# A change to a kernel

A Trainium2 kernel in raw Bass. Each change is traced through the code before it is run; then its result is given, and at the end why.

## The inputs

From the reference program:

~~~python
D_MODEL = 1024
BATCH = 1
SEQ = 128
DEPTH = 2
DEC_BATCH = 1
DEC_SEQ = 256
PAST_LEN = 128
GRID_W = 64
A_WIDTH = D_MODEL // 4
B_WIDTH = D_MODEL // 4
C_WIDTH = D_MODEL // 2
MIX_WIDTH = A_WIDTH + B_WIDTH + C_WIDTH
N_HEADS_ATTN = 8
HEAD_DIM = C_WIDTH // N_HEADS_ATTN
POOL_WINDOWS = (2, 4, 8, 16)
N_POOL_GROUPS = 4
POOL_GROUP_C = B_WIDTH // N_POOL_GROUPS
NA_ROWS_MAX = 8
NA_COLS = 16
NA_QB = NA_COLS
NA_KB = 2 * NA_COLS
PEER_HEADS = 8
PEER_KEYS = 128
PEER_EXPERTS = PEER_KEYS * PEER_KEYS
PEER_TOPK = 16
PEER_QDIM = 256
PEER_HALF = PEER_QDIM // 2
PEER_CHUNK = 128
IN_COLS = 3 * A_WIDTH + B_WIDTH + 3 * C_WIDTH
IN_SPLITS = [A_WIDTH, 2 * A_WIDTH, 3 * A_WIDTH, 3 * A_WIDTH + B_WIDTH,
             3 * A_WIDTH + B_WIDTH + C_WIDTH, 3 * A_WIDTH + B_WIDTH + 2 * C_WIDTH]
N_MOD = 6
EPS = 1e-6
NEG_INF = -1e30
kernel_name = 'hybrid_conv_pool_natten_peer_diffusion_step'
_drawn_inputs = setup_inputs
def setup_inputs(seed: int = 0) -> dict:
    key = jax.random.key(seed)
    ks = jax.random.split(key, 21)
    nrm = jax.random.normal
    f32 = jnp.float32
    D = D_MODEL
    return {
        'x_prompt': nrm(ks[0], (BATCH, SEQ, D), f32),
        'x_sample': nrm(ks[1], (DEC_BATCH, DEC_SEQ, D), f32),
        'c': nrm(ks[2], (DEC_BATCH, D), f32),
        'cache_k': nrm(ks[3], (DEC_BATCH, DEPTH, N_HEADS_ATTN, PAST_LEN, HEAD_DIM), f32),
        'cache_v': nrm(ks[4], (DEC_BATCH, DEPTH, N_HEADS_ATTN, PAST_LEN, HEAD_DIM), f32),
        'c_ctx': nrm(ks[5], (D,), f32),
        'norm1_g': 1.0 + 0.1 * nrm(ks[6], (DEPTH, D), f32),
        'norm2_g': 1.0 + 0.1 * nrm(ks[7], (DEPTH, D), f32),
        'w_ada': nrm(ks[8], (DEPTH, D, N_MOD * D), f32) * (0.5 * D ** -0.5),
        'b_ada': 0.02 * nrm(ks[9], (DEPTH, N_MOD * D), f32),
        'w_in': nrm(ks[10], (DEPTH, D, IN_COLS), f32) * D ** -0.5,
        'conv_w': nrm(ks[11], (DEPTH, 3, A_WIDTH), f32) * 3 ** -0.5,
        'pool_w': nrm(ks[12], (DEPTH, N_POOL_GROUPS, POOL_GROUP_C, POOL_GROUP_C), f32) * POOL_GROUP_C ** -0.5,
        'pool_scale': 1.0 + 0.1 * nrm(ks[13], (DEPTH, B_WIDTH), f32),
        'rpb': 0.1 * nrm(ks[14], (DEPTH, N_HEADS_ATTN, 2 * NA_ROWS_MAX - 1, 2 * NA_COLS - 1), f32),
        'w_out': nrm(ks[15], (DEPTH, MIX_WIDTH, D), f32) * MIX_WIDTH ** -0.5,
        'peer_wq': nrm(ks[16], (DEPTH, D, PEER_HEADS * PEER_QDIM), f32) * D ** -0.5,
        'peer_subkeys': nrm(ks[17], (DEPTH, PEER_HEADS, 2, PEER_KEYS, PEER_HALF), f32) * PEER_HALF ** -0.5,
        'peer_u': nrm(ks[18], (DEPTH, PEER_EXPERTS, D), f32) * D ** -0.5,
        'peer_v': nrm(ks[19], (DEPTH, PEER_EXPERTS, D), f32) * 0.5,
        'final_g': 1.0 + 0.1 * nrm(ks[20], (D,), f32),
    }
def setup_inputs(seed=0):
    import zlib
    import numpy as np
    out = dict(_drawn_inputs(seed))
    spreads = {}
    factors = {'rpb': 7.575}
    for name, (base, spread) in spreads.items():
        noise = np.random.default_rng([zlib.crc32(name.encode()), seed]).standard_normal(out[name].shape)
        drawn = base * np.exp(spread * noise) if base else spread * noise
        out[name] = __import__('jax').numpy.asarray(drawn.astype(out[name].dtype))
    for name, factor in factors.items():
        out[name] = (out[name] * factor).astype(out[name].dtype)
    return out
~~~

## The kernel

This version passes the check below. Parts that the changes do not touch are left out, as marked.

~~~python
from contextlib import ExitStack
import numpy as np
import concourse.bass as bass
from concourse import mybir
F32 = mybir.dt.float32
F32R = mybir.dt.float32r
U32 = mybir.dt.uint32
BF16 = mybir.dt.bfloat16
ALU = mybir.AluOpType
ACT = mybir.ActivationFunctionType
AX = mybir.AxisListType
P = 128
D = 1024
KC = D // P
DEPTH = 2
TCTX, TLAT = 128, 256
T = TCTX + TLAT
TB = T // P
# ... lines 19 to 23 left out
NH, HD = 8, 64
SCALE = HD ** -0.5
GRID = 64
ROWS = TLAT // GRID
NCOLS = 16
DR, DC = 15, 31
TPW = 2 * GRID - 1
KEYS = TLAT + 128
PAD = 8
PW = T + 4 * PAD
SEG_AT = (PAD, TCTX + 3 * PAD)
PH, TOPK, NK = 8, 16, 128
HP = 2 * PH
NB = NK
G = 4
NG = NB // G
NEG = -3.0e38
ROW_ADA, ROW_G1, ROW_G2, ROW_PS, ROW_CONV, ROW_FG, NROWS = 0, 48, 56, 64, 66, 72, 80
# ... lines 42 to 50 stand in the diff
WR = 4
U_PER = NB // 2
# ... lines 53 to 58 stand in the diff
ALONE = NB - 8
ROUTE_STEPS = 15
BASE = 16512
class Signal:
    def __init__(self, nc, ctx, name, per, credit=0):
        self.sem = ctx.enter_context(nc.semaphore(name))
        self.per, self.credit = per, credit
    def at(self, l, k):
        return l * self.per + (self.credit + k)
class Chain:
    def __init__(self, eng, sig, base, per):
        self.eng, self.sem, self.base, self.per, self.n = eng, sig.sem, base, per, 0
    def then(self, ins, passed=None):
        self.n += 1
        ins.then_inc(self.sem, 1)
        self.eng.wait_ge(self.sem, self.base + self.n)
        if passed is not None:
            self.eng.sem_inc(passed.sem, 1)
    def close(self):
        assert self.n == self.per, (self.n, self.per)
def build(nc, x_prompt, x_sample, c, cache_k, cache_v, c_ctx, norm1_g, norm2_g, w_ada, b_ada, w_in, conv_w,
# ... lines 80 to 83 left out
    def at(name, shape, dtype=F32, offset=None):
        size = (2 if dtype == BF16 else 4) * int(np.prod(shape[1:]))
        if offset is None:
            offset = place[0]
            place[0] += -(-size // 32) * 32
        assert offset + size <= nc.sbuf_usable_end, (name, offset + size)
        return nc.alloc_sbuf_tensor_at(name, list(shape), dtype, offset=offset)
    cst = at("cst", [P, C_FLIP])
    x = at("x", [P, KC, T])
    h = at("h", [P, KC, T])
# ... lines 94 to 104 stand in the diff
    branch = at("branch", [P, 6, T])
    pool_in = at("pool_in", [P, 2, PW])
    pool_s = at("pool_s", [P, 2, PW])
# ... lines 108 to 111 left out
    kT = at("kT", [P, 4, T])
    vN = at("vN", [P, TB, CW])
    y = at("y", [P, KC, T])
    k_out = at("k_out", [P, CW])
    cK = at("cK", [P, CW])
    cV = at("cV", [P, CW])
    cKT = at("cKT", [P, 4, P])
# ... lines 119 to 125 stand in the diff
    place[0] = arena
    h_hi = at("h_hi", [P, KC, T], F32R)
    h_lo = at("h_lo", [P, KC, T], F32R)
    u_hi = at("u_hi", [P, 2, KC, P], F32R)
    u_lo = at("u_lo", [P, 2, KC, P], F32R)
# ... lines 131 to 162 left out
    ps = ctx.enter_context(nc.psum_tensor([P, 8, 512], F32))
    tab_dram = nc.dram_tensor("bias_scratch", (NH * DR, TPW), F32)
    gate_dram = nc.dram_tensor("gate_scratch", (NK, P, T), F32).ap()
    act_dram = nc.dram_tensor("act_scratch", (NB, P, T), F32).ap()
    ident = cst[:, C_ID:C_ID + P]
    flip = mix_cst[:, 0:P]
# ... lines 169 to 173 left out
    def S(name, per, credit=0):
        return Signal(nc, ctx, name, per, credit)
# ... lines 176 to 178 left out
    xi_evac = S("xi_evac", 0)
    c_tr = S("c_tr", 0)
    silu_rdy = S("silu_rdy", 0)
    zero_rdy = S("zero_rdy", 0)
    vec_ld = S("vec_ld", 16 * 6)
    vec_tr = S("vec_tr", 1, credit=1)
    vec_rdy = S("vec_rdy", 1)
    w_ld = [S(f"w_ld{i}", 16 * FILLS) for i in range(WR)]
# ... lines 187 to 201 stand in the diff
    kc_evac = S("kc_evac", 1)
    kv_st = S("kv_st", 32)
    cache_ld = S("cache_ld", 32)
# ... lines 205 to 215 left out
    pool_mm = S("pool_mm", 1)
    branch_rdy = S("branch_rdy", 1)
    NU = 3 * NH
# ... lines 219 to 225 stand in the diff
    o_mm = S("o_mm", NU)
    o_evac = S("o_evac", NU, credit=2)
    xo_mm = S("xo_mm", KC)
    xo_evac = S("xo_evac", KC, credit=2)
    pq_mm = S("pq_mm", HP)
    pq_evac = S("pq_evac", HP, credit=2)
    sk_mm = S("sk_mm", 4)
    sk_evac = S("sk_evac", 4)
# ... lines 234 to 264 left out
    vhi_rdy = S("vhi_rdy", NV)
    vlo_rdy = S("vlo_rdy", NV, credit=4 * G)
    v_mm = S("v_mm", NV, credit=4)
# ... lines 268 to 274 stand in the diff
    dve_passed = S("dve_passed", 0)
    pool_passed = S("pool_passed", 0)
    pe_passed = S("pe_passed", 0)
    sp_passed = S("sp_passed", 0)
# ... lines 279 to 287 stand in the diff
                unit_step(i, n, False)
        for n in range(4 * G):
            unit_step(NG // 2 - 1, n, True)
    @block.sync
    def _(sp):
        sp.sem_inc(g_st.sem, g_st.credit)
        sp.dma_start(cst[:], consts[:, 0:C_FLIP]).then_inc(const_ld.sem, 16)
        for tb, src in ((0, x_prompt[0]), (1, x_sample[0, 0:P]), (2, x_sample[0, P:2 * P])):
            sp.dma_start(x_nat[:, tb], src).then_inc(x_ld.sem, 16)
        sp.dma_start(c_nat[0:KC], c_ctx.rearrange("(k p) -> k p", p=P)).then_inc(const_ld.sem, 16)
        sp.dma_start(c_nat[KC:16], c[0].rearrange("(k p) -> k p", p=P)).then_inc(const_ld.sem, 16)
        with sp.Fori(0, DEPTH) as l:
            sp.wait_ge(vec_tr.sem, vec_tr.at(l, 0))
            for row, n, src in ((ROW_ADA, 48, b_ada), (ROW_G1, 8, norm1_g), (ROW_G2, 8, norm2_g),
                                (ROW_PS, 2, pool_scale)):
                sp.dma_start(vec_nat[row:row + n], src[l].rearrange("(k p) -> k p", p=P)) \
                  .then_inc(vec_ld.sem, 16)
            sp.dma_start(vec_nat[ROW_CONV:ROW_CONV + 6], conv_w[l].rearrange("w (k p) -> (w k) p", p=P)) \
              .then_inc(vec_ld.sem, 16)
# ... lines 307 to 314 stand in the diff
                        dst = wring[:, n % WR]
                if n >= W_SK0:
                    tile = peer_subkeys[l].rearrange("h q k d -> k (h q) d")[:, (n - W_SK0) * 8:
                                                                             (n - W_SK0 + 1) * 8]
                    dst = wring[:, n % WR].rearrange("p k n -> p (k n)")[:, 0:8 * P] \
                        .rearrange("p (s d) -> p s d", s=8)
                if n < WR:
                    sp.wait_ge(vlo_rdy.sem, vlo_rdy.at(l, G * (n + 1 - WR)))
                else:
                    sp.wait_ge(w_used.sem, w_used.at(l, n + 1 - WR))
                sp.dma_start(dst, tile).then_inc(w_ld[n % WR].sem, 16)
            def load_u(n, slot):
                sp.dma_start(wring[:, slot].rearrange("p k n -> p (k n)").rearrange("p (b d) -> p b d", b=2),
                             peer_u[l, bass.ds(n * (2 * P), 2 * P)].rearrange("(b p) d -> p b d", b=2)) \
                  .then_inc(w_ld[slot].sem, 16)
            def store_gates(tb, piece):
                keys = slice(piece * (NK // PIECES), (piece + 1) * (NK // PIECES))
                sp.dma_start(gate_dram[keys, :, bass.ds(tb * P, P)].rearrange("a b t -> b a t"), g_all[:, keys]) \
                  .then_inc(g_st.sem, 16)
            for n in range(WR):
                sp.wait_ge(w_used.sem, w_used.at(l, W_PER + n + 1 - WR))
                load_u(n, n)
            def more_u(i, gates_of=None, piece=0):
                for s in range(WR):
                    sp.wait_ge(ut_mm.sem, ut_mm.at(l, 0) + (i * (4 * WR) + 4 * (s + 1 - WR)))
# ... lines 340 to 355 left out
            def load_v(g, half, slot):
                sp.dma_start(wring[:, slot].rearrange("p k n -> p (k n)").rearrange("p (b d) -> p b d", b=G),
                             peer_v[l, bass.ds(g * (G * P), G * P), half * 512:(half + 1) * 512]
                             .rearrange("(b p) d -> p b d", b=G)).then_inc(w_ld[slot].sem, 16)
            sp.wait_ge(g_st.sem, g_st.at(l, 16 * PIECES * TB))
            sp.wait_ge(act_st.sem, act_st.at(l, 16 * 2 * G))
            sp.sem_inc(sp_passed.sem, 1)
            load_ga(0, 0)
            load_ga(1, 1)
            for n in range(WR):
                sp.wait_ge(ut_mm.sem, ut_mm.at(l, 2 * NB + 4 * (n + 1 - WR)))
                load_v(n // 2, n % 2, n)
            sp.wait_ge(act_st.sem, act_st.at(l, 16 * NB))
            sp.sem_inc(sp_passed.sem, 1)
            def group_loads(g, n, ga=True):
# ... lines 371 to 373 left out
                for half in range(2):
                    slot = 2 * n + half
                    sp.wait_ge(vlo_rdy.sem, l * NV + (g * (2 * G) + (G * (half - 3) + vlo_rdy.credit)))
# ... lines 377 to 380 left out
        for tb, dst in ((0, y_prompt[0]), (1, y_sample[0, 0:P]), (2, y_sample[0, P:2 * P])):
            sp.wait_ge(fo_evac.sem, 2 * (tb + 1))
            sp.dma_start(dst, y_nat[:, tb]).then_inc(y_st.sem, 16)
        sp.wait_ge(y_st.sem, 16 * TB)
# ... lines 385 to 393 stand in the diff
            pool.wait_ge(xi_evac.sem, 2 * TB)
# ... lines 395 to 400 stand in the diff
            pool.dma_start(bias_tab[0:NH * DR, GRID - NCOLS:GRID - NCOLS + DC],
                           rpb[l].rearrange("h r c -> (h r) c")).then_inc(tab_ld.sem, 16)
            for g in range(4):
                half = slice((g % 2) * 64, (g % 2) * 64 + 64)
                pool.dma_start(pool_blk[half, g // 2, half], pool_w[l, g]).then_inc(poolw_ld.sem, 16)
# ... lines 406 to 410 left out
            pool.sem_inc(pool_passed.sem, 1)
            pool.dma_start(tab_dram.ap(), bias_tab[0:NH * DR, :]).then_inc(tab_st.sem, 16)
            pool.wait_ge(tab_st.sem, tab_st.at(l, 16))
            pool.sem_inc(pool_passed.sem, 1)
            for r in range(ROWS):
                for hd in range(NH):
                    src = bass.AP(tab_dram, (hd * DR + 7 - r) * TPW, [[1, GRID], [TPW, ROWS], [1, GRID]])
                    dst = bias[(r % 2) * GRID:(r % 2 + 1) * GRID, r // 2, hd].rearrange(
                        "p (a b) -> p a b", a=ROWS)
                    pool.dma_start(dst, src).then_inc(bias_ld.sem, 16)
            pool.wait_ge(bias_ld.sem, bias_ld.at(l, 16 * ROWS * NH))
            pool.sem_inc(pool_passed.sem, 1)
            pool.wait_ge(mix_ld.sem, mix_ld.at(l, 16))
            pool.sem_inc(pool_passed.sem, 1)
            nc.gpsimd.tensor_tensor(bias_v, bias_v, colmask.unsqueeze(1).to_broadcast([P, 2 * NH * ROWS, GRID]),
                                    ALU.add).then_inc(bias_rdy.sem, 1)
            pool.wait_ge(pj_evac.sem, pj_evac.at(l, 22))
            pool.sem_inc(pool_passed.sem, 1)
# ... lines 429 to 431 left out
            pool.sem_inc(pool_passed.sem, 1)
# ... lines 433 to 435 left out
            pool.sem_inc(pool_passed.sem, 1)
            def store_acts(first, last):
                with pool.Fori(first // 2, last // 2) as i:
                    for b in range(2):
                        pool.wait_ge(gelu_rdy.sem, l * NB + (i * 2 + (b + 1 + gelu_rdy.credit)))
                        pool.sem_inc(pool_passed.sem, 1)
                        pool.dma_start(act_dram[i * 2 + b], act_h[:, b]).then_inc(act_st.sem, 16)
                        pool.wait_ge(act_st.sem, (l * NB + (i * 2 + (b + 1))) * 16)
                        pool.sem_inc(act_free.sem, 1)
            store_acts(0, ALONE)
            pool.wait_ge(g_st.sem, g_st.at(l, 16 * PIECES * TB))
            pool.sem_inc(pool_passed.sem, 1)
            nc.gpsimd.memset(acc[:], 0.0).then_inc(acc_zero.sem, 1)
            store_acts(ALONE, NB)
    @block.tensor
# ... lines 451 to 461 stand in the diff
        for n in range(2 * TB):
            tb, half = divmod(n, 2)
            for k in range(4):
                src = x_nat[:, tb, (half * 4 + k) * P:(half * 4 + k + 1) * P]
                last = nc.tensor.transpose(ps[:, n, k * P:(k + 1) * P], src, ident)
            last.then_inc(xi_mm.sem, 1)
        with pe.Fori(0, DEPTH) as l:
            pe.wait_ge(vec_ld.sem, vec_ld.at(l, 16 * 6))
# ... lines 470 to 501 stand in the diff
                    m = 16 + (n - W_IN0 - 8) * TB + tb
                    pe.wait_ge(pj_evac.sem, pj_evac.at(l, m - 1))
                    for k in range(KC):
                        last = nc.tensor.matmul(ps[:, m % 2, 0:WCOLS], h[:, k, tb * P:(tb + 1) * P], w[:, k],
                                                start=(k == 0), stop=(k == KC - 1))
                    last.then_inc(pj_mm.sem, 1)
                pe.wait_ge(pj_mm.sem, pj_mm.at(l, m + 1))
                pe.sem_inc(w_used.sem, 1)
            pe.wait_ge(pj_evac.sem, pj_evac.at(l, 16))
# ... lines 511 to 515 left out
            pe.wait_ge(mods_rdy.sem, mods_rdy.at(l, 1))
# ... lines 517 to 520 left out
            pe.wait_ge(vec_rdy.sem, vec_rdy.at(l, 1))
# ... lines 522 to 525 left out
            pe.wait_ge(pj_evac.sem, pj_evac.at(l, 22))
            pe.wait_ge(ck_evac.sem, ck_evac.at(l, 1))
            pe.wait_ge(kc_evac.sem, kc_evac.at(l, 1))
            pe.wait_ge(branch_rdy.sem, branch_rdy.at(l, 1))
            def scores(n):
# ... lines 531 to 557 stand in the diff
                    head, b, blocks, _ = unit(m)
                    pair = slice((head // 2) * P, (head // 2 + 1) * P)
                    values = [vN[:, 0, pair]] if b == 0 else [vN[:, 1, pair], vN[:, 2, pair], cV[:, pair]]
# ... lines 561 to 574 stand in the diff
                for k in range(4):
                    at_ = ((n % 2) * 4 + k) * P
                    last = nc.tensor.transpose(ps[:, (2, 3, 4, 7)[n], k * P:(k + 1) * P], w[:, at_:at_ + P], ident)
                last.then_inc(sk_mm.sem, 1)
                if n % 2:
                    pe.wait_ge(sk_mm.sem, sk_mm.at(l, n + 1))
                    pe.sem_inc(w_used.sem, 1)
# ... lines 582 to 590 left out
            pe.wait_ge(pq_evac.sem, pq_evac.at(l, HP))
# ... lines 592 to 594 left out
            def hidden_step(jb, s, transpose=True):
                J = l * NB + (jb * 8 + s)
                if transpose:
                    slot, b = ((s + 1) // 2) % WR, (s + 1) % 2
                    if b == 0:
                        pe.wait_ge(w_ld[slot].sem, (l * FILLS + (jb + (W_PER // WR + (s + 1) // 8 + 1))) * 16)
                    rows = wring[:, slot].rearrange("p k n -> p (k n)")
                    for hh in range(2):
                        pe.wait_ge(ulo_rdy.sem, 2 * J + (hh + 3))
                        for k in range(4):
                            at_ = b * D + (4 * hh + k) * P
# ... lines 606 to 642 left out
            def unit_step(i, n, last_units):
                M = l * NV + (i * (4 * G) + n)
                group, half, b = n // (2 * G), (n // G) % 2, n % G
                bank = 3 * half
                pe.wait_ge(vlo_rdy.sem, M + (1 + vlo_rdy.credit))
# ... lines 648 to 650 left out
                if b == 0:
                    pe.wait_ge(ac_evac.sem, l * (2 * NG) + (i * 4 + (2 * group + half + 1)))
                for tb in range(TB):
                    cols = slice(tb * P, (tb + 1) * P)
# ... lines 655 to 660 left out
            pe.sem_inc(pe_passed.sem, 1)
            output_units(pe, unit_step)
            for k in range(KC):
                pe.wait_ge(ac_evac.sem, ac_evac.at(l, 2 * NG))
                pe.wait_ge(xa_evac.sem, xa_evac.at(l, k - 1))
                for tb in range(TB):
# ... lines 667 to 674 stand in the diff
            for k in range(4):
                last = nc.tensor.transpose(ps[:, bank, k * P:(k + 1) * P], h[:, half * 4 + k, tb * P:(tb + 1) * P],
                                           ident)
            last.then_inc(fo_mm.sem, 1)
    @block.scalar
# ... lines 680 to 715 stand in the diff
                src = ps[:, m % 2, 0:T]
                if m < 6:
                    last = nc.scalar.copy(branch[:, m], src)
# ... lines 719 to 731 left out
                last.then_inc(pj_evac.sem, 1)
            act.wait_ge(kc_mm.sem, kc_mm.at(l, 1))
            nc.scalar.copy(k_out[:], ps[:, 5]).then_inc(kc_evac.sem, 1)
            act.wait_ge(ck_mm.sem, ck_mm.at(l, 1))
            nc.scalar.copy(cKT[:].rearrange("p k m -> p (k m)"), ps[:, 6]).then_inc(ck_evac.sem, 1)
            for n in range(NU + 2):
# ... lines 738 to 746 stand in the diff
                    act.wait_ge(t_mm.sem, t_mm.at(l, m + 1))
                    if m >= 2:
                        act.wait_ge(o_mm.sem, o_mm.at(l, m - 1))
                    nc.scalar.copy(prT[:, m % 2].rearrange("p k q -> p (k q)")[:, 0:cols],
                                   ps[:, 2 + m % 2, 0:cols]).then_inc(t_evac.sem, 1)
                if n >= 2:
                    m = n - 2
# ... lines 754 to 765 stand in the diff
                nc.scalar.copy(pq[:, m], ps[:, m % 2, 0:T]).then_inc(pq_evac.sem, 1)
            for n in range(4):
                act.wait_ge(sk_mm.sem, sk_mm.at(l, n + 1))
                nc.scalar.copy(skT[:, 4 * n:4 * n + 4].rearrange("p s k -> p (s k)"), ps[:, (2, 3, 4, 7)[n]]) \
# ... lines 770 to 776 left out
            def hidden_step(jb, s, transpose=True, gelu=True):
                J = l * NB + (jb * 8 + s)
                if gelu:
                    p = (s - 1) % 2
                    act.wait_ge(h_mm.sem, J + h_mm.credit)
# ... lines 782 to 784 left out
                if transpose:
                    for hh in range(2):
                        act.wait_ge(ut_mm.sem, 2 * J + (hh + 3))
                        act.wait_ge(h_mm.sem, J + h_mm.credit)
# ... lines 789 to 820 left out
            def v_hi_step(i, n, lap=0):
# ... lines 822 to 824 left out
                act.wait_ge(w_ld[tile].sem, (l * FILLS + (i + ((W_PER + U_PER) // WR + 1 + lap))) * 16)
# ... lines 826 to 828 left out
            def w_hi_step(B, at_, p):
                act.wait_ge(w32_rdy.sem, l * NB + (B + 1))
                nc.scalar.copy(w_hi[:, at_], w32[:, p]).then_inc(whi_rdy.sem, 1)
# ... lines 832 to 838 left out
            def unit_step(i, n, last_units):
                if not (last_units and n >= 4 * G - 2):
                    v_hi_step(i, n + 2, (n + 2) // (4 * G))
                if n % 2 == 0 and not (last_units and n >= 2 * G):
# ... lines 843 to 849 stand in the diff
            bank = (0, 1, 2, 3, 4, 6)[n]
            act.wait_ge(fo_mm.sem, n + 1)
            nc.scalar.copy(y_nat[:, tb, half * 512:(half + 1) * 512], ps[:, bank]).then_inc(fo_evac.sem, 1)
    @block.vector
    def _(dve):
        for sig in (xo_evac, ulo_rdy, vlo_rdy, ac_evac, xa_evac):
            dve.sem_inc(sig.sem, sig.credit)
        V = nc.vector
        def norm(N):
            ch = Chain(dve, norm_ch, N * 5, 5)
            var, std, r = norm_t[:, 0], norm_t[:, 1], norm_t[:, 2]
            dve.wait_ge(sum_mm.sem, N + 1)
            V.tensor_scalar(var, ps[:, 5, 0:T], 1.0 / D, EPS, ALU.mult, ALU.add).then_inc(var_rdy.sem, 1)
            dve.wait_ge(std_rdy.sem, N + 1)
            ch.then(V.reciprocal(r, std))
            ch.then(V.tensor_tensor(std, r, r, ALU.mult))
            ch.then(V.tensor_tensor(std, std, var, ALU.mult))
# ... lines 867 to 873 stand in the diff
                                              mods[:, gate_row + k, v:v + 1], x[:, k, seg_cols(v)],
                                              ALU.mult, ALU.add)
            last.then_inc(evac.sem, 1)
        dve.wait_ge(const_ld.sem, 48)
# ... lines 878 to 894 stand in the diff
            def tap(w, b):
                return vecs[:, ROW_CONV + 2 * w + b:ROW_CONV + 2 * w + b + 1]
            for b in range(2):
                last = V.tensor_scalar(y[:, b], conv_u[:, b], tap(1, b), None, ALU.mult)
            ch.then(last)
# ... lines 900 to 909 left out
            dve.wait_ge(pj_evac.sem, pj_evac.at(l, 8))
# ... lines 911 to 918 left out
            for v, (lo, hi) in enumerate(SEGS):
                cols = slice(SEG_AT[v], SEG_AT[v] + hi - lo)
# ... lines 921 to 923 left out
            for v, (lo, hi) in enumerate(SEGS):
                cols = slice(SEG_AT[v], SEG_AT[v] + hi - lo)
# ... lines 926 to 928 left out
            for b, bank in enumerate((4, 7)):
                last = V.tensor_scalar(y[:, 2 + b], ps[:, bank, 0:T], vecs[:, ROW_PS + b:ROW_PS + b + 1], None,
                                       ALU.mult)
            last.then_inc(branch_rdy.sem, 1)
            ch = Chain(dve, att_ch, att_ch.at(l, 0), 2 * NU)
            for n in range(NU + 1):
                if n < NU:
# ... lines 936 to 950 stand in the diff
                dve.wait_ge(xo_mm.sem, xo_mm.at(l, k + 1))
                add_gated(GT1, k % 2, k, xo_evac)
# ... lines 953 to 955 left out
            def hidden_step(jb, s):
                J = l * NB + (jb * 8 + s)
                for hh in range(2):
                    dve.wait_ge(uhi_rdy.sem, 2 * J + (hh + 3))
                    part_ = slice(4 * hh, 4 * hh + 4)
# ... lines 961 to 964 left out
            with dve.Fori(0, TB) as tb:
# ... lines 966 to 970 left out
                dve.sem_inc(dve_passed.sem, 1)
# ... lines 972 to 1103 left out
            def add_sums(i, e):
                half = e % 2
                dve.wait_ge(v_mm.sem, l * NV + (i * (4 * G) + (G * (e + 1) + v_mm.credit)))
                dve.wait_ge(ac_evac.sem, l * (2 * NG) + (i * 4 + (e + 1)))
                for tb in range(TB):
                    cols = slice(half * 512, (half + 1) * 512)
# ... lines 1110 to 1134 left out
def constants():
# ... lines 1136 to 1145 left out
    for b in range(2):
        for half in range(2):
            w = 2 ** (2 * b + half + 1)
            for lo, hi in SEGS:
                t, n = np.arange(hi - lo), hi - lo
                count = np.clip(t + w - 1 - w // 2, 0, n - 1) - np.clip(t - w // 2, 0, n - 1) + 1
# ... lines 1152 to 1173 left out
~~~

## The check

Each version is built for the chip and then run in the instruction-level simulator with its race detector on. The run must end, and the outputs must be finite and agree with the reference within bounds. A version can fail by a data race, a semaphore race, a deadlock, NaN or inf, wrong values, a read of memory that it has not written, or a refusal by the build. The simulator fills memory that was never written with NaN and refuses most reads of bytes that still belong to an earlier tile.

## Change 1, to the kernel above

~~~diff
--- before.py
+++ after.py
@@ -42,9 +42,10 @@
 SH1, SC1, GT1, SH2, SC2, GT2 = (KC * i for i in range(6))
 C_ID, C_ONE, C_IOTA, C_FLIP, C_MASK, C_RCNT = 0, 128, 256, 384, 512, 576
 NCONST = C_RCNT + 2 * T
-N_ADA, N_IN, N_OUT, N_WQ = 24, 10, 4, 8
-W_IN0 = N_ADA
-W_OUT0 = W_IN0 + N_IN
+N_ADA1, N_ADA2, N_IN, N_OUT, N_WQ = 8, 16, 10, 4, 8
+W_IN0 = N_ADA1
+W_ADA2 = W_IN0 + N_IN
+W_OUT0 = W_ADA2 + N_ADA2
 W_WQ0 = W_OUT0 + N_OUT
 W_SK0 = W_WQ0 + N_WQ
 W_PER = W_SK0 + 2
@@ -53,6 +54,7 @@
 V_PER = 2 * NG
 assert W_PER % WR == 0 and U_PER % WR == 0 and V_PER % WR == 0
 FILLS = (W_PER + U_PER + V_PER) // WR
+ADA_TURN = 18
 TOPK_STEPS, GATE_STEPS = 16, 16
 EXP_STEP = 11
 PIECES = 8
@@ -94,11 +96,10 @@
     wring = at("wring", [P, WR, KC, WCOLS])
     vec_nat = at("vec_nat", [P, P])
     vecs = at("vecs", [P, NROWS])
-    silu_c = at("silu_c", [P, KC, 2])
+    silu_c = at("silu_c", [P, KC, 32])
     mods = at("mods", [P, 6 * KC, 2])
     gs = at("gs", [P, 2, KC, 2])
-    pool_blk = at("pool_blk", [P, 2, P])
-    stat = at("stat", [P, 2, 4])
+    stat = at("stat", [P, 3, 4])
     iota4 = at("iota4", [P, P, 4], BF16)
     arena = place[0]
     x_nat = at("x_nat", [P, TB, D], offset=arena)
@@ -119,7 +120,9 @@
     bias_tab = at("bias_tab", [P, TPW])
     bias = at("bias", [P, 2, NH, TLAT])
     norm_t = at("norm_t", [P, 3, T])
-    pr = at("pr", [P, 2, KEYS])
+    pool_blk = at("pool_blk", [P, 2, P])
+    mod_raw = at("mod_raw", [P, 8 * P])
+    pr = at("pr", [P, 3, KEYS])
     prT = at("prT", [P, 2, 3, P])
     c_nat = at("c_nat", [16, P])
     mix_cst = at("mix_cst", [P, NCONST - C_FLIP])
@@ -187,15 +190,17 @@
     mix_ld = S("mix_ld", 16)
     iota_rdy = S("iota_rdy", 0)
     w_used = S("w_used", W_PER)
-    sq_rdy = S("sq_rdy", 2)
+    sq_rdy = S("sq_rdy", 2 * KC)
     sum_mm = S("sum_mm", 2)
     var_rdy = S("var_rdy", 2)
     std_rdy = S("std_rdy", 2)
-    xn_rdy = S("xn_rdy", 2)
-    h_rdy = S("h_rdy", 2)
+    xn_rdy = S("xn_rdy", 2 * 4)
+    h_rdy = S("h_rdy", 2 * 4)
     norm_ch = S("norm_ch", 2 * 5)
-    mods_rdy = S("mods_rdy", 1)
-    mods_ch = S("mods_ch", 1)
+    ada_evac = S("ada_evac", 2)
+    ada_tr = S("ada_tr", 2)
+    mods_rdy = S("mods_rdy", 2)
+    mods_ch = S("mods_ch", 2)
     pj_mm = S("pj_mm", 22)
     pj_evac = S("pj_evac", 22, credit=2)
     kc_mm = S("kc_mm", 1)
@@ -219,7 +224,7 @@
     s_mm = S("s_mm", NU)
     att_ch = S("att_ch", 2 * NU)
     nmax_rdy = S("nmax_rdy", NU)
-    exp_rdy = S("exp_rdy", NU, credit=2)
+    exp_rdy = S("exp_rdy", NU, credit=3)
     pr_rdy = S("pr_rdy", NU)
     t_mm = S("t_mm", NU)
     t_evac = S("t_evac", NU, credit=2)
@@ -268,7 +273,7 @@
     ac_evac = S("ac_evac", 2 * NG, credit=2)
     acc_zero = S("acc_zero", 1)
     xa_mm = S("xa_mm", KC)
-    xa_evac = S("xa_evac", KC, credit=2)
+    xa_evac = S("xa_evac", KC, credit=KC)
     fo_mm = S("fo_mm", 0)
     fo_evac = S("fo_evac", 0)
     y_st = S("y_st", 0)
@@ -279,9 +284,15 @@
     block = ctx.enter_context(nc.Block())
     def seg_cols(v):
         return slice(SEGS[v][0], SEGS[v][1])
+    def ada_tile(slot):
+        return wring[:, slot].rearrange("p k n -> p (k n)").rearrange("p (k n) -> p k n", k=KC // 2)
     def unit(n):
         head, b = divmod(n, 3)
         return head, b, (3 if b else 1), slice(b * P, (b + 1) * P)
+    def s_bank(n):
+        return (0, 1, 6)[n % 3]
+    def o_cols(n):
+        return slice((n % 2) * P, (n % 2 + 1) * P)
     def output_units(eng, unit_step):
         with eng.Fori(0, NG // 2 - 1) as i:
             for n in range(4 * G):
@@ -307,8 +318,13 @@
             sp.dma_start(vec_nat[ROW_FG:ROW_FG + 8], final_g.rearrange("(k p) -> k p", p=P)) \
               .then_inc(vec_ld.sem, 16)
             for n in range(W_PER):
-                for first, count, src in ((0, N_ADA, w_ada), (W_IN0, N_IN, w_in), (W_OUT0, N_OUT, w_out),
-                                          (W_WQ0, N_WQ, peer_wq)):
+                for first, count, ada in ((0, N_ADA1, 0), (W_ADA2, N_ADA2, N_ADA1)):
+                    if first <= n < first + count:
+                        cols, half = divmod(n - first + ada, 2)
+                        tile = w_ada[l, half * (D // 2):(half + 1) * (D // 2)].rearrange(
+                            "(k p) n -> p k n", p=P)[:, :, cols * 512:(cols + 1) * 512]
+                        dst = ada_tile(n % WR)
+                for first, count, src in ((W_IN0, N_IN, w_in), (W_OUT0, N_OUT, w_out), (W_WQ0, N_WQ, peer_wq)):
                     if first <= n < first + count:
                         tile = src[l].rearrange("(k p) n -> p k n", p=P)[:, :, (n - first) * WCOLS:
                                                                          (n - first + 1) * WCOLS]
@@ -385,9 +401,7 @@
     @block.gpsimd
     def _(pool):
         pool.sem_inc(act_free.sem, act_free.credit)
-        nc.gpsimd.memset(pool_blk[:], 0.0).then_inc(zero_rdy.sem, 1)
-        pool.wait_ge(zero_rdy.sem, 1)
-        pool.sem_inc(pool_passed.sem, 1)
+        nc.gpsimd.memset(silu_c[:], 0.0).then_inc(zero_rdy.sem, 1)
         with pool.Fori(0, DEPTH) as l:
             pool.wait_ge(xa_evac.sem, xa_evac.at(l, 0))
             pool.sem_inc(pool_passed.sem, 1)
@@ -395,6 +409,7 @@
             pool.sem_inc(pool_passed.sem, 1)
             pool.dma_start(mix_cst[:], consts[:, C_FLIP:]).then_inc(mix_ld.sem, 16)
             nc.gpsimd.memset(bias_tab[:], 0.0)
+            nc.gpsimd.memset(pool_blk[:], 0.0)
             nc.gpsimd.memset(pool_in[:], 0.0).then_inc(pad_rdy.sem, 1)
             pool.wait_ge(pad_rdy.sem, pad_rdy.at(l, 1))
             pool.sem_inc(pool_passed.sem, 1)
@@ -451,11 +466,12 @@
     def _(pe):
         for sig in (vec_tr, gq_mm, h_mm, v_mm):
             pe.sem_inc(sig.sem, sig.credit)
-        def sums(N):
-            pe.wait_ge(sq_rdy.sem, N + 1)
-            for k in range(KC):
+        def sums(N, blocks):
+            for k in blocks:
+                pe.wait_ge(sq_rdy.sem, N * KC + (k + 1))
                 last = nc.tensor.matmul(ps[:, 5, 0:T], ones, h[:, k], start=(k == 0), stop=(k == KC - 1))
-            last.then_inc(sum_mm.sem, 1)
+                if k == KC - 1:
+                    last.then_inc(sum_mm.sem, 1)
         pe.wait_ge(const_ld.sem, 48)
         pe.wait_ge(x_ld.sem, 16 * TB)
         nc.tensor.transpose(ps[:, 7, 0:16], c_nat[:], ident[0:16, 0:16]).then_inc(c_tr.sem, 1)
@@ -470,32 +486,49 @@
             pe.wait_ge(silu_rdy.sem, 1)
             nc.tensor.transpose(ps[:, 7, 0:NROWS], vec_nat[0:NROWS], ident[0:NROWS, 0:NROWS]) \
                 .then_inc(vec_tr.sem, 1)
-            sums(2 * l)
+            sums(2 * l, range(KC))
             def tile_in(n):
                 pe.wait_ge(w_ld[n % WR].sem, w_ld[n % WR].at(l, 16 * (n // WR + 1)))
                 return wring[:, n % WR]
-            for n in range(N_ADA):
-                w = tile_in(n)
-                for b in range(2):
-                    blk = 2 * n + b
-                    for k in range(KC):
-                        last = nc.tensor.matmul(ps[:, 6, 2 * blk:2 * blk + 2], w[:, k, b * P:(b + 1) * P],
-                                                silu_c[:, k], start=(k == 0), stop=(k == KC - 1))
+            def modulation(n, t, banks):
+                tile_in(n)
+                w = ada_tile(n % WR)
+                cols, half = divmod(t, 2)
+                out = slice((cols % 4) * P, (cols % 4 + 1) * P)
+                for k in range(KC // 2):
+                    for j in range(4):
+                        last = nc.tensor.matmul(ps[32 * j:32 * j + 32, banks[cols // 4], out],
+                                                silu_c[:, half * (KC // 2) + k], w[:, k, j * P:(j + 1) * P],
+                                                start=(half == 0 and k == 0),
+                                                stop=(half == 1 and k == KC // 2 - 1))
                 last.then_inc(w_used.sem, 1)
-            def column_blocks(tiles, first, mm, evac, src):
+            def modulation_turned(part_, banks):
+                pe.wait_ge(ada_evac.sem, ada_evac.at(l, part_ + 1))
+                for i, bank in enumerate(banks):
+                    for k in range(4):
+                        at_ = (4 * i + k) * P
+                        last = nc.tensor.transpose(ps[:, bank, k * P:(k + 1) * P], mod_raw[:, at_:at_ + P], ident)
+                last.then_inc(ada_tr.sem, 1)
+            for n in range(N_ADA1):
+                modulation(n, n, (6,))
+            modulation_turned(0, (6,))
+            def column_blocks(tiles, first, mm, evac, src, h_part=None, after=None):
                 for n in tiles:
                     w = tile_in(n)
                     for b in range(2):
                         m = 2 * (n - first) + b
                         pe.wait_ge(evac.sem, evac.at(l, m - 1))
                         for k in range(KC):
+                            if h_part is not None and m == 0 and k % 2 == 0:
+                                pe.wait_ge(h_rdy.sem, h_rdy.at(l, 4 * h_part + k // 2 + 1))
                             last = nc.tensor.matmul(ps[:, m % 2, 0:T], w[:, k, b * P:(b + 1) * P], src[:, k],
                                                     start=(k == 0), stop=(k == KC - 1))
                         last.then_inc(mm.sem, 1)
+                        if after is not None:
+                            after(m)
                     pe.wait_ge(mm.sem, mm.at(l, m + 1))
                     pe.sem_inc(w_used.sem, 1)
-            pe.wait_ge(h_rdy.sem, h_rdy.at(l, 1))
-            column_blocks(range(W_IN0, W_IN0 + 8), W_IN0, pj_mm, pj_evac, h)
+            column_blocks(range(W_IN0, W_IN0 + 8), W_IN0, pj_mm, pj_evac, h, h_part=0)
             for n in (W_IN0 + 8, W_IN0 + 9):
                 w = tile_in(n)
                 for tb in range(TB):
@@ -531,27 +564,33 @@
                 head, b, _, q_cols = unit(n)
                 rows = slice((head % 2) * HD, (head % 2 + 1) * HD)
                 q = qT[rows, head // 2, q_cols]
-                pe.wait_ge(exp_rdy.sem, exp_rdy.at(l, n - 1))
+                pe.wait_ge(exp_rdy.sem, exp_rdy.at(l, n - 2))
+                bank = s_bank(n)
                 if b == 0:
-                    nc.tensor.matmul(ps[:, n % 2, 0:P], q, kT[rows, head // 2, 0:TCTX], start=True, stop=True) \
+                    nc.tensor.matmul(ps[:, bank, 0:P], q, kT[rows, head // 2, 0:TCTX], start=True, stop=True) \
                         .then_inc(s_mm.sem, 1)
                 else:
-                    nc.tensor.matmul(ps[:, n % 2, 0:TLAT], flip, bias[:, b - 1, head], start=True, stop=False)
-                    nc.tensor.matmul(ps[:, n % 2, 0:TLAT], q, kT[rows, head // 2, TCTX:T], start=False, stop=True)
-                    nc.tensor.matmul(ps[:, n % 2, TLAT:KEYS], q, cKT[rows, head // 2], start=True, stop=True) \
+                    nc.tensor.matmul(ps[:, bank, 0:TLAT], flip, bias[:, b - 1, head], start=True, stop=False)
+                    nc.tensor.matmul(ps[:, bank, 0:TLAT], q, kT[rows, head // 2, TCTX:T], start=False, stop=True)
+                    nc.tensor.matmul(ps[:, bank, TLAT:KEYS], q, cKT[rows, head // 2], start=True, stop=True) \
                         .then_inc(s_mm.sem, 1)
             pe.wait_ge(bias_rdy.sem, bias_rdy.at(l, 1))
             scores(0)
+            scores(1)
             for n in range(NU + 1):
-                if n + 1 < NU:
-                    scores(n + 1)
+                if n + 2 < NU:
+                    scores(n + 2)
+                if n < N_ADA2:
+                    modulation(W_ADA2 + n, n, (4, 7))
+                if n == ADA_TURN:
+                    modulation_turned(1, (4, 7))
                 if n < NU:
                     head, b, blocks, _ = unit(n)
                     pe.wait_ge(pr_rdy.sem, pr_rdy.at(l, n + 1))
                     pe.wait_ge(t_evac.sem, t_evac.at(l, n - 1))
                     for k in range(blocks):
                         last = nc.tensor.transpose(ps[:, 2 + n % 2, k * P:(k + 1) * P],
-                                                   pr[:, n % 2, k * P:(k + 1) * P], ident)
+                                                   pr[:, n % 3, k * P:(k + 1) * P], ident)
                     last.then_inc(t_mm.sem, 1)
                 if n >= 1:
                     m = n - 1
@@ -561,14 +600,14 @@
                     pe.wait_ge(t_evac.sem, t_evac.at(l, m + 1))
                     pe.wait_ge(o_evac.sem, o_evac.at(l, m - 1))
                     for k in range(blocks):
-                        last = nc.tensor.matmul(ps[:, 5 + m % 2, 0:P], values[k], prT[:, m % 2, k],
+                        last = nc.tensor.matmul(ps[:, 5, o_cols(m)], values[k], prT[:, m % 2, k],
                                                 start=(k == 0), stop=(k == blocks - 1))
                     last.then_inc(o_mm.sem, 1)
             pe.wait_ge(o_evac.sem, o_evac.at(l, NU))
-            column_blocks(range(W_OUT0, W_OUT0 + N_OUT), W_OUT0, xo_mm, xo_evac, y)
-            sums(2 * l + 1)
-            pe.wait_ge(h_rdy.sem, h_rdy.at(l, 2))
-            column_blocks(range(W_WQ0, W_WQ0 + N_WQ), W_WQ0, pq_mm, pq_evac, h)
+            column_blocks(range(W_OUT0, W_OUT0 + N_OUT), W_OUT0, xo_mm, xo_evac, y,
+                          after=lambda m: sums(2 * l + 1, [m - 2] if m >= 2 else []))
+            sums(2 * l + 1, (KC - 2, KC - 1))
+            column_blocks(range(W_WQ0, W_WQ0 + N_WQ), W_WQ0, pq_mm, pq_evac, h, h_part=1)
             for n in range(4):
                 tile = W_SK0 + n // 2
                 w = tile_in(tile)[:].rearrange("p k n -> p (k n)")
@@ -667,8 +706,8 @@
                     last = nc.tensor.transpose(ps[:, k % 2, tb * P:(tb + 1) * P], acc[:, tb, k * P:(k + 1) * P],
                                                ident)
                 last.then_inc(xa_mm.sem, 1)
-        sums(2 * DEPTH)
-        pe.wait_ge(h_rdy.sem, 2 * DEPTH + 1)
+        sums(2 * DEPTH, range(KC))
+        pe.wait_ge(h_rdy.sem, 4 * (2 * DEPTH + 1))
         for n in range(2 * TB):
             tb, half = divmod(n, 2)
             bank = (0, 1, 2, 3, 4, 6)[n]
@@ -680,36 +719,44 @@
     def _(act):
         for sig in (pj_evac, exp_rdy, t_evac, o_evac, pq_evac, s_next, gq_evac, gelu_rdy):
             act.sem_inc(sig.sem, sig.credit)
+        def squares(x_in, l, rise):
+            for k in range(KC):
+                act.wait_ge(x_in.sem, x_in.at(l, rise + k + 1))
+                nc.scalar.activation(h[:, k], x[:, k], ACT.Square).then_inc(sq_rdy.sem, 1)
         def norm(N, l, which):
-            nc.scalar.activation(h[:], x[:], ACT.Square).then_inc(sq_rdy.sem, 1)
             act.wait_ge(var_rdy.sem, N + 1)
             nc.scalar.activation(norm_t[:, 1], norm_t[:, 0], ACT.Sqrt).then_inc(std_rdy.sem, 1)
-            act.wait_ge(xn_rdy.sem, N + 1)
-            if which is None:
-                for k in range(KC):
+            if which is not None:
+                act.wait_ge(mods_rdy.sem, mods_rdy.at(l, which + 1))
+            for k in range(KC):
+                if k % 2 == 0:
+                    act.wait_ge(xn_rdy.sem, N * 4 + (k // 2 + 1))
+                if which is None:
                     last = nc.scalar.activation(h[:, k], h[:, k], ACT.Copy, scale=vecs[:, ROW_FG + k:ROW_FG + k + 1])
-            else:
-                act.wait_ge(mods_rdy.sem, mods_rdy.at(l, 1))
-                shift = (SH1, SH2)[which]
-                for k in range(KC):
+                else:
+                    shift = (SH1, SH2)[which]
                     for v in range(2):
                         last = nc.scalar.activation(h[:, k, seg_cols(v)], h[:, k, seg_cols(v)], ACT.Identity,
                                                     scale=gs[:, which, k, v:v + 1],
                                                     bias=mods[:, shift + k, v:v + 1])
-            last.then_inc(h_rdy.sem, 1)
+                if k % 2:
+                    last.then_inc(h_rdy.sem, 1)
         for n in range(2 * TB):
             tb, half = divmod(n, 2)
             act.wait_ge(xi_mm.sem, n + 1)
             nc.scalar.copy(x[:, half * 4:half * 4 + 4, tb * P:(tb + 1) * P],
                            ps[:, n].rearrange("p (k t) -> p k t", t=P)).then_inc(xi_evac.sem, 1)
         act.wait_ge(c_tr.sem, 1)
-        nc.scalar.activation(silu_c[:], ps[:, 7, 0:16].rearrange("p (v k) -> p k v", v=2), ACT.Silu) \
+        act.wait_ge(zero_rdy.sem, 1)
+        nc.scalar.activation(silu_c[:, :, 0:2], ps[:, 7, 0:16].rearrange("p (v k) -> p k v", v=2), ACT.Silu) \
             .then_inc(silu_rdy.sem, 1)
         with act.Fori(0, DEPTH) as l:
+            act.wait_ge(xi_evac.sem, 2 * TB)
+            squares(xa_evac, l, -KC)
             act.wait_ge(vec_tr.sem, vec_tr.at(l, 1))
             nc.scalar.copy(vecs[:], ps[:, 7, 0:NROWS]).then_inc(vec_rdy.sem, 1)
-            act.wait_ge(xi_evac.sem, 2 * TB)
-            act.wait_ge(xa_evac.sem, xa_evac.at(l, 0))
+            act.wait_ge(w_used.sem, w_used.at(l, N_ADA1))
+            nc.scalar.copy(mod_raw[:, 0:4 * P], ps[:, 6]).then_inc(ada_evac.sem, 1)
             norm(2 * l, l, 0)
             for m in range(22):
                 act.wait_ge(pj_mm.sem, pj_mm.at(l, m + 1))
@@ -738,9 +785,14 @@
                 if n < NU:
                     keys = P if unit(n)[1] == 0 else KEYS
                     act.wait_ge(nmax_rdy.sem, nmax_rdy.at(l, n + 1))
-                    nc.scalar.activation(pr[:, n % 2, 0:keys], ps[:, n % 2, 0:keys], ACT.Exp,
-                                         bias=stat[:, n % 2, 1:2], accum_out=stat[:, n % 2, 2:3]) \
+                    nc.scalar.activation(pr[:, n % 3, 0:keys], ps[:, s_bank(n), 0:keys], ACT.Exp,
+                                         bias=stat[:, n % 3, 1:2], accum_out=stat[:, n % 3, 2:3]) \
                         .then_inc(exp_rdy.sem, 1)
+                if n == ADA_TURN:
+                    act.wait_ge(w_used.sem, w_used.at(l, W_ADA2 + N_ADA2))
+                    for i, bank in enumerate((4, 7)):
+                        last = nc.scalar.copy(mod_raw[:, i * 4 * P:(i + 1) * 4 * P], ps[:, bank])
+                    last.then_inc(ada_evac.sem, 1)
                 if 1 <= n <= NU:
                     m = n - 1
                     cols = unit(m)[2] * P
@@ -754,12 +806,12 @@
                     head, _, _, q_cols = unit(m)
                     rows = slice((head % 2) * HD, (head % 2 + 1) * HD)
                     act.wait_ge(o_mm.sem, o_mm.at(l, m + 1))
-                    nc.scalar.copy(y[rows, 4 + head // 2, q_cols], ps[rows, 5 + m % 2, 0:P]) \
+                    nc.scalar.copy(y[rows, 4 + head // 2, q_cols], ps[rows, 5, o_cols(m)]) \
                         .then_inc(o_evac.sem, 1)
-            act.wait_ge(xo_evac.sem, xo_evac.at(l, KC))
+            squares(xo_evac, l, 0)
             norm(2 * l + 1, l, 1)
             act.wait_ge(kv_st.sem, kv_st.at(l, 32))
-            act.wait_ge(h_rdy.sem, h_rdy.at(l, 2))
+            act.wait_ge(h_rdy.sem, h_rdy.at(l, 8))
             nc.scalar.copy(h_hi[:], h[:]).then_inc(hh_rdy.sem, 1)
             for m in range(HP):
                 act.wait_ge(pq_mm.sem, pq_mm.at(l, m + 1))
@@ -843,7 +895,7 @@
                     b = n // 2 + G
                     w_hi_step(i * (2 * G) + b, b % (2 * G), b % 2)
             output_units(act, unit_step)
-        act.wait_ge(xa_evac.sem, xa_evac.at(DEPTH, 0))
+        squares(xa_evac, DEPTH, -KC)
         norm(2 * DEPTH, None, None)
         for n in range(2 * TB):
             tb, half = divmod(n, 2)
@@ -867,7 +919,9 @@
             ch.then(V.tensor_scalar(std, std, -0.5, 1.5, ALU.mult, ALU.add))
             ch.then(V.tensor_tensor(r, r, std, ALU.mult))
             ch.close()
-            V.tensor_tensor(h[:], x[:], r.unsqueeze(1).to_broadcast([P, KC, T]), ALU.mult).then_inc(xn_rdy.sem, 1)
+            for k in range(0, KC, 2):
+                V.tensor_tensor(h[:, k:k + 2], x[:, k:k + 2], r.unsqueeze(1).to_broadcast([P, 2, T]), ALU.mult) \
+                    .then_inc(xn_rdy.sem, 1)
         def add_gated(gate_row, bank, k, evac):
             for v in range(2):
                 last = V.scalar_tensor_tensor(x[:, k, seg_cols(v)], ps[:, bank, seg_cols(v)],
@@ -878,17 +932,20 @@
         V.tensor_copy(iota4[:], iota.unsqueeze(2).to_broadcast([P, P, 4])).then_inc(iota_rdy.sem, 1)
         with dve.Fori(0, DEPTH) as l:
             norm(2 * l)
-            dve.wait_ge(w_used.sem, w_used.at(l, N_ADA))
-            dve.wait_ge(vec_rdy.sem, vec_rdy.at(l, 1))
-            ch = Chain(dve, mods_ch, mods_ch.at(l, 0), 1)
-            ch.then(V.tensor_tensor(mods[:], ps[:, 6, 0:12 * KC].rearrange("p (j v) -> p j v", v=2),
-                                    vecs[:, 0:48].unsqueeze(2).to_broadcast([P, 48, 2]), ALU.add))
-            ch.close()
-            for which, (part_, row) in enumerate(((SC1, ROW_G1), (SC2, ROW_G2))):
-                last = V.scalar_tensor_tensor(gs[:, which], mods[:, part_:part_ + KC], 1.0,
-                                              vecs[:, row:row + KC].unsqueeze(2).to_broadcast([P, KC, 2]),
-                                              ALU.add, ALU.mult)
-            last.then_inc(mods_rdy.sem, 1)
+            def modulation(which, banks, scale, gain):
+                dve.wait_ge(ada_tr.sem, ada_tr.at(l, which + 1))
+                dve.wait_ge(vec_rdy.sem, vec_rdy.at(l, 1))
+                ch = Chain(dve, mods_ch, mods_ch.at(l, which), 1)
+                for i, bank in enumerate(banks):
+                    rows = slice(16 * (which + i), 16 * (which + i + 1))
+                    last = V.tensor_tensor(mods[:, rows], ps[:, bank].rearrange("p (j v) -> p j v", v=32)[:, :, 0:2],
+                                           vecs[:, rows].unsqueeze(2).to_broadcast([P, 16, 2]), ALU.add)
+                ch.then(last)
+                ch.close()
+                V.scalar_tensor_tensor(gs[:, which], mods[:, scale:scale + KC], 1.0,
+                                       vecs[:, gain:gain + KC].unsqueeze(2).to_broadcast([P, KC, 2]),
+                                       ALU.add, ALU.mult).then_inc(mods_rdy.sem, 1)
+            modulation(0, (6,), SC1, ROW_G1)
             dve.wait_ge(pj_evac.sem, pj_evac.at(l, 6))
             ch = Chain(dve, conv_ch, conv_ch.at(l, 0), 4)
             ch.then(V.tensor_tensor(conv_u[:], branch[:, 4:6], branch[:, 0:2], ALU.mult))
@@ -936,15 +993,17 @@
                     head, b, _, _ = unit(n)
                     keys = P if b == 0 else KEYS
                     dve.wait_ge(s_mm.sem, s_mm.at(l, n + 1))
-                    ch.then(V.reduce_max(stat[:, n % 2, 0:1], ps[:, n % 2, 0:keys], AX.X))
-                    V.tensor_scalar(stat[:, n % 2, 1:2], stat[:, n % 2, 0:1], -1.0, None, ALU.mult) \
+                    ch.then(V.reduce_max(stat[:, n % 3, 0:1], ps[:, s_bank(n), 0:keys], AX.X))
+                    V.tensor_scalar(stat[:, n % 3, 1:2], stat[:, n % 3, 0:1], -1.0, None, ALU.mult) \
                         .then_inc(nmax_rdy.sem, 1)
+                if n == ADA_TURN + 2:
+                    modulation(1, (4, 7), SC2, ROW_G2)
                 if n >= 1:
                     m = n - 1
                     keys = P if unit(m)[1] == 0 else KEYS
                     dve.wait_ge(exp_rdy.sem, exp_rdy.at(l, m + 1))
-                    ch.then(V.reciprocal(stat[:, m % 2, 3:4], stat[:, m % 2, 2:3]))
-                    V.tensor_scalar(pr[:, m % 2, 0:keys], pr[:, m % 2, 0:keys], stat[:, m % 2, 3:4], None,
+                    ch.then(V.reciprocal(stat[:, m % 3, 3:4], stat[:, m % 3, 2:3]))
+                    V.tensor_scalar(pr[:, m % 3, 0:keys], pr[:, m % 3, 0:keys], stat[:, m % 3, 3:4], None,
                                     ALU.mult).then_inc(pr_rdy.sem, 1)
             ch.close()
             for k in range(KC):
~~~

### Trace

1. Hunks in order.
- Constants: `w_ada` is split into 8 + 16 tiles, `W_ADA2` = 18, `W_OUT0` = 34, `ADA_TURN` = 18.
- Buffers: `silu_c` becomes [P,8,32]; `stat` and `pr` get 3 slots; `pool_blk` moves to the arena; `mod_raw` is new.
- Signals: `sq_rdy` 16, `xn_rdy` 8, `h_rdy` 8, `mods_rdy` 2, `mods_ch` 2; `ada_evac` and `ada_tr` are new; `exp_rdy` credit 3, `xa_evac` credit 8.
- Helpers: `ada_tile`, `s_bank` (0, 1, 6), `o_cols`.
- SP: `w_ada` tiles of [P,4,512].
- Pool: `silu_c` memset; `pool_blk` memset once per layer.
- PE: per-block `sums`; `modulation` into banks 6, 4, 7; `modulation_turned`; scores two units ahead; attention output in bank 5 only.
- ACT: `squares`, paired norm steps, `mod_raw` copies, 3-slot indices, reads of bank 5.
- DVE: paired normalisation, `modulation`, 3-slot indices.

2. Counts and space. `W_PER` = 8+10+16+4+8+2 = 48, as 24+10+4+8+2 was, so `FILLS` is unchanged. The persistent area changes by +960 −1024 +32 bytes. The arena grows by 1024+4096+1536 = 6656 bytes. Most buffer shapes are left out, so no total can be formed.

3. Modulation layout.
- SP n=0 gives cols 0, half 0; n=7 gives cols 3, half 1; n=18 gives `divmod(8,2)` = cols 4; n=33 gives cols 11, half 1.
- PE part 0 (t=0..7) fills bank 6; part 1 (t=0..15) fills banks 4 and 7.
- `ps[32j+v, cols*128+c]` holds column cols·512+128j+c. The transpose puts it at `[c, 128k+32j+v]`, so `(j v)` with v=32 gives row 4k+j.
- DVE `rows` are 0:16, then 16:32 and 32:48. `SC1` = 8:16 and `SC2` = 32:40 each fall in their own part.
- Are the output slices legal? The Trainium skill, "TensorE: Matmul & The Clock Gate", allows column tiles at output partitions 0, 32, 64, 96.
- Do the `start` flags clash? The four j groups sit in different quadrants, and each `cols` group ends (half 1, k=3) before the next starts. The layout matches the reference order.

4. First writers. `silu_c` columns 2:32 are zeroed by Pool; ACT has `act.wait_ge(zero_rdy.sem, 1)`, and PE waits on `silu_rdy`. `mod_raw[:, 0:512]` is written after `w_used.at(l, 8)` and read after `ada_evac.at(l, 1)`. Columns 0:1024 are written after `w_used` = 34 and read after `ada_evac.at(l, 2)`. The `pool_blk` memset follows the `xa_evac.at(l, 0)` and `xi_evac` waits. It precedes the `pool_in` memset, and each GpSimd core handles its own partitions of both in order, so `pad_rdy` covers it before the DMA. The removed `zero_rdy` self-wait is thereby replaced.

5. Banks 6, 4, 7.
- The bank 6 transposes wait for the ACT copy, and DVE waits on `ada_tr`.
- The matmul behind `ck_mm` is left out; `pe.wait_ge(mods_rdy.sem, mods_rdy.at(l, 1))` stands near it.
- Scores reach bank 6 after `ck_evac`.
- Banks 4 and 7 were read by DVE for pooling, and `pe.wait_ge(branch_rdy...)` precedes `modulation`.
- The later `sk_mm` transposes follow `h_rdy` part 1, which needs `mods_rdy.at(l, 2)`.
- These three banks always have one engine at a time.

6. Norm semaphores.
- `squares(xa_evac, l, -KC)` waits for 8l+k+1: values 1..8 at l=0 (the credit), 9..16 at l=1, 17..24 at the end. Each is the evacuation of block k.
- PE's `xa_evac.at(l, k - 1)` still means k−1 evacuations in this layer.
- `squares(xo_evac, l, 0)` waits for 8l+2+k+1, that is k+1 evacuations.
- `sums` covers k=0..5 through `after`, then 6 and 7. It uses bank 5 after `o_evac.at(l, NU)`.
- `h_rdy` rises by 4 per norm: waits 1..4, 5..8, final 20 = 2·8+4.
- DVE lines 953 to 955 and 961 to 970 are left out, so any `h_rdy` wait there is not judged.
- The printed counts all agree.

7. Three-slot attention. `scores(n)` waits for `exp_rdy.at(l, n - 2)` = n+1, that is n−2 real exps, units 0..n−3. At n=2 the credit suffices; n=3 (bank 0) needs exp 0; n=23 (bank 6) needs exp 20. Exp n overwrites `pr[:, n % 3]` after ACT waited on `t_mm` for unit n−2 in the previous trip. DVE rewrites `stat[:, n % 3]` after waiting for exp n−2. Slot reuse is guarded.

8. Cycle at `ADA_TURN`? PE trip 18 issues `scores(20)`, which needs exps 0..17, then waits on `ada_evac`. ACT trip 18 needs `nmax` 18 (scores issued in PE trip 16). Before that it needs `t_mm` 16 and `o_mm` 15, both from PE trip 16, and `w_used` 34 from trip 15. DVE blocks on `ada_tr` only at trip 20, after `pr_rdy` of unit 18. Every wait is met by earlier work.

9. Bank 5, attention output. PE trip n writes unit m=n−1: `matmul(ps[:, 5, o_cols(m)], ...)` after `t_evac.at(l, m + 1)` and `o_evac.at(l, m - 1)`. With credit 2 the second wait is m+1, so m−1 real evacuations, units 0..m−2. Unit m−1 is not covered. The old code put m−1 in the other bank (`5 + m % 2`); now both halves lie in bank 5.
- m=0: columns 0:128, no reader is active.
- m=1: the `o_evac` wait is 2, met by the credit. The `t_evac` wait is met by the `prT` copy in ACT trip 2. ACT's next instruction in that trip is `copy(y[...], ps[rows, 5, o_cols(0)])`, partitions 0:64, columns 0:128; its `o_mm` wait was met in PE trip 1. PE is released by the same `t_evac` increment and writes partitions 0:128, columns 128:256 of bank 5.
- m=12: the wait covers units 0..10, while ACT reads unit 11 (head 3, partitions 64:128, columns 128:256) against the write at 0:128.
- m=23: the same against unit 22.

Does another wait order the pair? `t_evac` fires before the read, `pr_rdy` comes from DVE and depends on exp only, and ACT's `o_mm.at(l, m + 1)` names the unit being read, not the next one. The Trainium skill, "PSUM — Partial Sum Buffer", states that a TensorE write and a ScalarE read in one bank and quadrant collide even at disjoint columns, and that PSUM is to be guarded by bank and quadrant. The write spans all four quadrants, so the ScalarE read and the TensorE write are unordered in one bank.

10. Remaining places. `add_gated(GT1, ...)` reads `mods[16:24]` after the chain wait in DVE trip 20. Each new DVE op has at most one PSUM input, Pool touches no PSUM, and the new transposes are fp32 128×128. Nothing further turns up here.

11. Weighing. Layout, counts, slot reuse and progress close in steps 3 to 8. The only fault found is step 9. It is present on every schedule, since no semaphore orders the pair, and is first met at unit 1 of layer 0. The lesser risks are arena space and a detector that compares bytes rather than banks. The expected outcome is a data race reported as a PSUM bank conflict on bank 5.

Verdict before the run: it fails with a data race (chance of passing: 17 in 100).

### Result

The version failed with a data race.

~~~text
PsumBankConflict: PSUM bank conflict (core 0): PE WRITE(ps_117) and the earlier Activation READ(ps_117) both use PSUM bank 5, partitions 0-31, and nothing orders them: the earlier instruction is Activation instruction #66 and engine PE is only synchronized with Activation instructions through #65.
Prior Instruction I-6230 : ACT TensorCopy wait:S[o_mm]>=R[Activation_tmp_6213] out=[dt.float32@y_70_set+1536:[[3072, 64], [1, 128]]] in=[dt.float32@ps_117_set+2560:[[4096, 64], [1, 128]]]  update:S[o_evac]++1
Current Instruction I-2017 :  PE Matmult wait:S[o_evac]>=R[PE_tmp_1924] out=[dt.float32@ps_117_set+2688:[[4096, 128], [1, 128]]] in=[dt.float32@prT_81_set+384:[[768, 128], [1, 128]], dt.float32@vN_69_set+512:[[1536, 128], [1, 128]]] start_tensor_calc=True stop_tensor_calc=False tile_size=(128, 128) tile_position=(0, 0) 
~~~

## Trying a fix

Step 9 of the trace found it. ACT's `o_evac` copy reads `ps` at +2560, bank 5 columns 0:128; PE's Matmult writes at +2688, columns 128:256. PE is synchronized through Activation #65, while the read is #66. `o_evac.at(l, m - 1)` leaves unit m-1 uncovered; PE needs m evacuations.

~~~diff
--- before.py
+++ after.py
@@ -599,5 +599,5 @@
                     values = [vN[:, 0, pair]] if b == 0 else [vN[:, 1, pair], vN[:, 2, pair], cV[:, pair]]
                     pe.wait_ge(t_evac.sem, t_evac.at(l, m + 1))
-                    pe.wait_ge(o_evac.sem, o_evac.at(l, m - 1))
+                    pe.wait_ge(o_evac.sem, o_evac.at(l, m))
                     for k in range(blocks):
                         last = nc.tensor.matmul(ps[:, 5, o_cols(m)], values[k], prT[:, m % 2, k],
~~~

With credit 2, `o_evac.at(l, m)` counts m real evacuations, so unit m-1 has left bank 5 before PE writes unit m. ACT makes that copy in trip m+1, from `o_mm` of PE trip m, so no cycle arises, `ADA_TURN` included. The next increment follows the new matmul. No buffer or total changes. What remains is a fault hidden behind this one, in left-out waits or in arena space, which the build already accepted. Chance of passing: 90 in 100.

The patched version passed the check.

The run confirms that making PE wait for unit m−1's copy removes the conflict and that no second fault shows in the simulator; the patched version was not run on a chip. The patch cures the fault. It gives up the overlap of unit m's output matmul with ACT's copy of unit m−1, which one shared bank does not allow.

## Why change 1 failed

The rule: PSUM is guarded by bank and quadrant, not by address, as the Trainium skill states under "PSUM — Partial Sum Buffer". Before the change the two units alternated between banks 5 and 6, so a wait that left the previous unit's copy open was enough.

A run on a chip would go wrong whenever the two overlap in time: that page reports `PSUM_COLLISION` and mostly wrong read data for this pair. Neither version was run on a chip.

The trace in hindsight. Step 9 decided it, with the right pair and the right wait. The runs settle two doubts of step 11: the arena fits, since the build gave a program, and for this pair of PSUM accesses by two different engines the detector compares banks, not bytes. Step 2 could form no space total; the `ck_mm` and `mods_rdy` point in step 5 and the DVE `h_rdy` remark in step 6 rested on left-out lines. The patched version differs by the one `o_evac` wait and passes, so those places raised nothing in the simulator.

To carry over. When a PSUM double buffer moves from two banks into two column ranges of one bank, recount the writer's wait: where the two units share a quadrant, it must cover the evacuation of the unit just before, because accesses by two different engines collide per bank and quadrant whatever the columns.
